# A change to a kernel

A Trainium2 kernel in Tile for eight cores. Each change is traced through the code before it is run; then its result is given, and at the end why.

## The inputs

From the reference program:

~~~python
D_MODEL = 2048
BATCH = 1
SEQ = 512
DEPTH = 1
CHUNK = 64
N_BRANCH = 3
EPS = 1e-6
HG_DK = 128
HG_DV = 128
HG_WIDTH = D_MODEL // 2
HG_HEADS = HG_WIDTH // HG_DK
HG_VWIDTH = HG_HEADS * HG_DV
S5_WIDTH = D_MODEL // 2
S5_GROUP = 16
S5_GROUPS = S5_WIDTH // S5_GROUP
S5_STATE = 64
FOX_DH = 128
FOX_WIDTH = D_MODEL // 2
FOX_HEADS = FOX_WIDTH // FOX_DH
Q_BLOCK = 128
IN_SIZES = (HG_WIDTH, HG_WIDTH, HG_VWIDTH, HG_VWIDTH,
            S5_WIDTH, S5_WIDTH,
            FOX_WIDTH, FOX_WIDTH, FOX_WIDTH, FOX_HEADS, FOX_WIDTH,
            N_BRANCH * D_MODEL)
IN_WIDTH = sum(IN_SIZES)
kernel_name = 'hybrid_hgrn2_s5_fox_gated_merge'
_drawn_inputs = setup_float32
def setup_float32(seed: int = 0) -> dict:
    key = jax.random.key(0)
    ks = jax.random.split(key, 24)
    f32 = jnp.float32
    nrm = lambda k, shape, s: jax.random.normal(k, shape, f32) * s
    n_idx = jnp.arange(S5_STATE, dtype=f32)
    return {
        'x': nrm(ks[0], (BATCH, SEQ, D_MODEL), 1.0),
        'norm_g': 1.0 + nrm(ks[1], (DEPTH, D_MODEL), 0.02),
        'w_in': nrm(ks[2], (DEPTH, D_MODEL, IN_WIDTH), D_MODEL ** -0.5),
        'b_gate': nrm(ks[3], (DEPTH, N_BRANCH * D_MODEL), 0.02),
        'fox_bf': jax.random.uniform(ks[4], (DEPTH, FOX_HEADS), f32, 1.0, 4.0),
        'hg_lb': nrm(ks[5], (DEPTH, HG_WIDTH), 0.1),
        'hg_norm_g': 1.0 + nrm(ks[6], (DEPTH, HG_VWIDTH), 0.02),
        's5_a_re': -0.5 + nrm(ks[7], (DEPTH, S5_GROUPS, S5_STATE), 0.01),
        's5_a_im': math.pi * n_idx + nrm(ks[8], (DEPTH, S5_GROUPS, S5_STATE), 0.01),
        's5_log_dt': jax.random.uniform(ks[9], (DEPTH, S5_GROUPS), f32, math.log(1e-3), math.log(1e-1)),
        's5_b_re': nrm(ks[10], (DEPTH, S5_GROUPS, S5_STATE, S5_GROUP), (2 * S5_GROUP) ** -0.5),
        's5_b_im': nrm(ks[11], (DEPTH, S5_GROUPS, S5_STATE, S5_GROUP), (2 * S5_GROUP) ** -0.5),
        's5_c_re': nrm(ks[12], (DEPTH, S5_GROUPS, S5_GROUP, S5_STATE), (2 * S5_STATE) ** -0.5),
        's5_c_im': nrm(ks[13], (DEPTH, S5_GROUPS, S5_GROUP, S5_STATE), (2 * S5_STATE) ** -0.5),
        's5_d': nrm(ks[14], (DEPTH, S5_WIDTH), 1.0),
        's5_w_glu': nrm(ks[15], (DEPTH, S5_WIDTH, 2 * S5_WIDTH), S5_WIDTH ** -0.5),
        'w_br_a': nrm(ks[16], (DEPTH, HG_VWIDTH, D_MODEL), HG_VWIDTH ** -0.5),
        'w_br_b': nrm(ks[17], (DEPTH, S5_WIDTH, D_MODEL), S5_WIDTH ** -0.5),
        'w_br_c': nrm(ks[18], (DEPTH, FOX_WIDTH, D_MODEL), FOX_WIDTH ** -0.5),
        'w_out': nrm(ks[19], (DEPTH, D_MODEL, D_MODEL), D_MODEL ** -0.5),
        'final_g': 1.0 + nrm(ks[20], (D_MODEL,), 0.02),
    }
def setup_float32(seed=0):
    import zlib
    import numpy as np
    out = dict(_drawn_inputs(seed))
    spreads = {}
    factors = {'norm_g': 3.586,
     'b_gate': 8.0,
     'hg_norm_g': 24.294,
     's5_a_re': 64.0,
     's5_a_im': 64.0,
     's5_log_dt': 64.0,
     's5_b_re': 64.0,
     's5_b_im': 64.0,
     's5_c_re': 64.0,
     's5_c_im': 64.0,
     'final_g': 8.252}
    for name, (base, spread) in spreads.items():
        noise = np.random.default_rng([zlib.crc32(name.encode()), seed]).standard_normal(out[name].shape)
        drawn = base * np.exp(spread * noise) if base else spread * noise
        out[name] = __import__('jax').numpy.asarray(drawn.astype(out[name].dtype))
    for name, factor in factors.items():
        out[name] = (out[name] * factor).astype(out[name].dtype)
    return out
def setup_inputs():
    return {k: jnp.asarray(v).astype(jnp.bfloat16) for k, v in setup_float32(0).items()}
~~~

## The kernel

This version passes the check below. Parts that the changes do not touch are left out, as marked.

~~~python
import math
import ml_dtypes
import numpy as np
import concourse.tile as tile
from concourse import bass, mybir
from concourse.libnrt import PhysicalAddress
from concourse.replica_groups import get_dma_mask_from_physical, logical_to_physical_core_id
BF = mybir.dt.bfloat16
F32 = mybir.dt.float32
I32 = mybir.dt.int32
ACT = mybir.ActivationFunctionType
OP = mybir.AluOpType
AX = mybir.AxisListType
D = 2048
T = 512
KC = 16
L = 4
NCH = T // L
NK = L + 1 + NCH
EPS = 1e-6
OFF = dict(hq=0, hf=1024, hi=2048, hgate=3072, su=4096, sgate=5120, fq=6144, fk=7168, fv=8192, ff=9216,
           fgate=9224, mg=10248)
GROUP = [list(range(8))]
MAGIC = 12582912.0
LEVELS = (256, 128, 64, 32, 16, 8, 4, 2, 1)
def input_shard_spec():
    ax = ("core_a", "core_b", "hbm")
    return {
        "x": (None, None, ax),
        "norm_g": (None, ax),
        "hg_norm_g": (None, ax),
        "fox_bf": (None, ax),
        "s5_a_re": (None, ax, None),
        "s5_a_im": (None, ax, None),
        "s5_log_dt": (None, ax),
        "s5_b_re": (None, ax, None, None),
        "s5_b_im": (None, ax, None, None),
# ... lines 38 to 45 left out
def _constants():
    p = np.arange(128)
    ident = np.eye(128)
    negtri = (p[:, None] <= p[None, :]).astype(np.float64)
    maskneg = np.where(p[None, :] > p[:, None], -1e30, 0.0)
    lm = np.zeros((128, 6, 32))
    sl = p % 32
    tl = np.arange(32)
    for n, b in enumerate((16, 8, 4, 2, 1)):
        same = (sl[:, None] // (2 * b)) == (tl[None, :] // (2 * b))
        lm[:, n] = same & ((sl[:, None] // b) % 2 == 0) & ((tl[None, :] // b) % 2 == 1)
    lm[:, 5] = sl[:, None] == tl[None, :]
    bmask = (p[:, None] // 32) == np.arange(4)[None, :]
    kk = np.broadcast_to(np.concatenate([np.arange(L + 1), L * np.arange(NCH)])[None, :], (128, NK))
    glm = np.stack([((p // 16) % 2) == 0, ((p // 16) % 2) == 1], 1)
    return np.concatenate([ident, negtri, maskneg, lm.reshape(128, 192), bmask, kk, glm], 1).astype(ml_dtypes.bfloat16)
def kernel(tc, ins, outs):
    nc = tc.nc
    V, S, G, PE = nc.vector, nc.scalar, nc.gpsimd, nc.tensor
    out = outs[0]
    x = ins["x"][0]
    w_in = ins["w_in"][0].rearrange("(k p) n -> p k n", p=128)
    consts = _constants()
    ctab = nc.inline_tensor(consts, name="ctab")
    with tc.tile_pool(name="sb", bufs=1) as sb, tc.tile_pool(name="wk", bufs=2) as wk, \
            tc.tile_pool(name="ps", bufs=1, space=bass.MemoryType.PSUM) as pp:
        def acc(shape=(128, 512), dt=F32):
            return pp.tile(list(shape), dt, name="acc", tag="acc", bufs=4)
        def mix(shape=(128, 512), dt=F32):
            return pp.tile(list(shape), dt, name="mix", tag="mix", bufs=4)
        def t(shape, dt=F32, name=None, tag=None):
            return sb.tile(list(shape), dt, name=name, tag=tag or name)
        xs = t((128, 4, 256), BF, "xs")
        nc.sync.dma_start(out=xs[:], in_=x.rearrange("(a p) d -> p a d", p=128))
        cst = t((128, consts.shape[1]), BF, "cst")
        S.dma_start(out=cst[:, 0:128], in_=ctab[:, 0:128])
        identb = cst[:, 0:128]
        mneg = cst[:, 256:384]
        lmask = cst[:, 384:576].rearrange("p (l t) -> p l t", l=6)
        bmask = cst[:, 576:580]
        kk_c = cst[:, 580:580 + NK]
        glm = cst[:, 580 + NK:582 + NK]
        rown = t((2, 128), BF, "rown")
        S.dma_start(out=rown[:], in_=ins["norm_g"].rearrange("o (k p) -> (o k) p", p=128))
        S.dma_start(out=cst[:, 128:], in_=ctab[:, 128:])
        rows = t((8, 128), BF, "rows")
        G.dma_start(out=rows[0:4, :], in_=ins["s5_a_re"].rearrange("o (i g) p -> (o i) (g p)", g=2))
        G.dma_start(out=rows[4:8, :], in_=ins["s5_a_im"].rearrange("o (i g) p -> (o i) (g p)", g=2))
        ldt4 = t((4, 2), BF, "ldt4")
        G.dma_start(out=ldt4[:], in_=ins["s5_log_dt"].rearrange("o (i g) -> (o i) g", g=2))
        rowm = t((2, 128), BF, "rowm")
        bB = t((128, 2, 4, 16), BF, "bB")
        cM = t((128, 2, 64), BF, "cM")
        cN = t((128, 2, 2, 64), BF, "cN")
        for r, nm in enumerate(("re", "im")):
            G.dma_start(out=cM[:, r, :], in_=ins["s5_c_" + nm].rearrange("o g c p -> (o g c) p"))
        foxb = t((128, 1), BF, "foxb")
        pid = nc.sync.partition_id()
        Wt = {}
        def wload(name, seg, width, extra=0, into=None, ks=slice(0, KC)):
            w = into if into is not None else t((128, KC, width), BF, "W" + name)[:]
            off = OFF[seg] + extra
            nc.sync.dma_start(out=w[:, ks, :], in_=w_in[:, ks, bass.ds(pid * width + off, width)])
            Wt[name] = w
        W1 = t((128, KC, 128), BF, "W1", "slS")
        M0 = t((128, KC, 256), BF, "M0", "slC")
        for j in range(2):
            wload("mg0", "mg", 256, into=M0[:], ks=slice(8 * j, 8 * j + 8, 2))
        ntri = t((128, 512), BF, "ntri")
        V.memset(ntri[:], 1.0)
        onesb = t((128, 128), BF, "onesb")
        V.memset(onesb[:], 1.0)
        ones = t((128, 1), F32, "ones")
        V.memset(ones[:], 1.0)
# ... lines 120 to 134 left out
        V.memset(S32[:], 0.0)
        warm = mix()
        def warmup(n):
            for _ in range(n):
                PE.matmul(warm[:], lhsT=onesb[:], rhs=ntri[:], start=True, stop=True)
        def rsqrt(dst, src, scale):
            S.activation(dst, src, ACT.Abs_reciprocal_sqrt, scale=scale, bias=epsc[:, 0:1])
        xT = t((128, 2, 8, 520), BF, "xT")
        xm = t((128, 2, 520), BF, "xm")
        pcn = t((128, 2), F32, "pcn")
        ssq = t((128, 4), F32, "ssq")
        first = [acc() for _ in range(3)]
        firstw = [W1[:], M0[:, :, 0:128], M0[:, :, 128:256]]
        def xk(k):
            return xT[:, k % 2, k // 2, 0:512]
        def xpiece(kh, th):
            lo, hi = 256 * th, 256 * th + 256 + (8 if (kh, th) == (1, 1) else 0)
            ev = xT[:, kh, :, lo:hi]
            with tc.collective(replica_groups=GROUP, shared_outs=[ev], sems=1, stream="x%d%d" % (kh, th)) as cc:
                (recv,) = cc.sems
                inc = cc.remote_dma_broadcast_einops(ev, xm[:, kh, lo:hi], remote_sem=recv, repeat="R p f -> S p R f")
                cc.wait_inc(recv, inc, acquire=[ev])
        def fproj(kh, th, ns):
            cs = slice(256 * th, 256 * th + 256)
            for n in ns:
                for r in range(8):
                    PE.matmul(first[n][:, cs], lhsT=firstw[n][:, 2 * r + kh, :], rhs=xT[:, kh, r, cs],
                              start=(kh == 0 and th == 0 and r == 0), stop=(kh == 1 and r == 7), skip_group_check=True)
        with tc.manual_schedule(engines={mybir.EngineType.PE, mybir.EngineType.Activation, mybir.EngineType.DVE}):
            warmup(7)
            pTn = mix((128, 2), BF)
            PE.transpose(pTn[:], rown[:], identb[0:2, 0:2])
            V.tensor_copy(out=pcn[:], in_=pTn[:])
            for kh in range(2):
                p = mix((128, 512), BF)
                for a in range(4):
                    PE.transpose(p[:, 128 * a:128 * a + 128], xs[:, a, 128 * kh:128 * kh + 128], identb)
                for th in range(2):
                    cs = slice(256 * th, 256 * th + 256)
                    V.tensor_scalar(xm[:, kh, cs], p[:, cs], pcn[:, kh:kh + 1], None, op0=OP.mult)
                    if (kh, th) == (0, 0):
                        V.tensor_copy(out=M0[:, 1:2, 0:1], in_=xm[:, 0:1, 0:1])
                        for j in range(2):
                            wload("mg0", "mg", 256, into=M0[:], ks=slice(8 * j + 1, 8 * j + 8, 2))
            for a in range(4):
                junk = wk.tile([128, 256], BF, name="junk", tag="junk", bufs=1)
                S.activation(junk[:], xs[:, a, :], ACT.Square, accum_out=ssq[:, a:a + 1])
            S.dma_start(out=rowm[0:1, :], in_=ins["s5_d"][:, :])
            S.dma_start(out=rowm[1:2, :], in_=ins["hg_norm_g"][:, :])
            S.dma_start(out=foxb[:], in_=ins["fox_bf"][:, :].to_broadcast([128, 1]))
            V.tensor_copy(out=xm[:, 1, 512:516], in_=ssq[:])
            V.tensor_tensor(xm[:, 1, 516:520], ssq[:], xm[:, 1, 512:516], op=OP.subtract)
            for kh in range(2):
                for th in range(2):
                    xpiece(kh, th)
            pT = mix((128, 8), BF)
            PE.transpose(pT[:], rows[:], identb[0:8, 0:8])
            pc = t((128, 8), F32, "pc")
            V.tensor_copy(out=pc[:], in_=pT[:])
            ar, ai = pc[:, 0:4], pc[:, 4:8]
            warmup(3)
            ldr = t((4, 2, 64), BF, "ldr")
            V.tensor_copy(out=ldr[:], in_=ldt4[:].unsqueeze(2).to_broadcast([4, 2, 64]))
            pT2 = mix((128, 4), BF)
            PE.transpose(pT2[:], ldr[:].rearrange("a g p -> a (g p)"), identb[0:4, 0:4])
            dt_ = t((128, 4), F32, "dt")
            ldc = t((128, 4), F32, "ldc")
            V.tensor_copy(out=ldc[:], in_=pT2[:])
            S.activation(dt_[:], ldc[:], ACT.Exp)
            sm = t((128, 12, 4), F32, "sm")
            thn, tmp, tmp2, den = [sm[:, i, :] for i in range(4)]
            V.scalar_tensor_tensor(thn, ai, 1.0 / (2.0 * math.pi), dt_[:], op0=OP.mult, op1=OP.mult)
            V.tensor_tensor(tmp, ar, dt_[:], op=OP.mult)
            V.tensor_scalar(tmp2, thn, MAGIC, -MAGIC, op0=OP.add, op1=OP.add)
            V.tensor_tensor(thn, thn, tmp2, op=OP.subtract)
            mk = t((128, 4, L + 1), F32, "mk")
            V.tensor_tensor(mk[:], tmp.unsqueeze(2).to_broadcast([128, 4, L + 1]),
                            kk_c[:, 0:L + 1].unsqueeze(1).to_broadcast([128, 4, L + 1]), op=OP.mult)
            S.activation(mk[:], mk[:], ACT.Exp)
            V.tensor_copy(out=W1[:, 0:1, 0:1], in_=xm[:, 0:1, 0:1])
            for j in range(4):
                wload("su", "su", 128, into=W1[:], ks=slice(4 * j, 4 * j + 4))
            for r, nm in enumerate(("re", "im")):
                nc.sync.dma_start(out=bB[:, r], in_=ins["s5_b_" + nm].rearrange("o (i g) p c -> (o g p) i c", g=2))
            W2 = t((128, 2, KC, 128), BF, "W2", "slH")
            for j in range(2):
                wload("hf", "hf", 128, into=W2[:, 0], ks=slice(8 * j, 8 * j + 8))
            wload("hq", "hq", 128, into=W2[:, 1])
            rowb = t((6, 128), BF, "rowb")
            for b in range(3):
                nc.sync.dma_start(out=rowb[2 * b:2 * b + 2, :], in_=ins["b_gate"][0, bass.ds(
                    pid * 256 + 2048 * b, 256)].rearrange("(k p) -> k p", p=128))
            wv = t((128, KC, 257), BF, "Wv", "slD")
            nc.sync.dma_start(out=wv[:, :, 0:128], in_=w_in[:, :, bass.ds(pid * 128 + OFF["hi"], 128)])
            nc.sync.dma_start(out=wv[:, :, 128:256], in_=w_in[:, :, bass.ds(pid * 128 + OFF["fv"], 128)])
            with nc.allow_non_contiguous_dma(reason="one forget-gate column"):
                nc.sync.dma_start(out=wv[:, :, 256:257], in_=w_in[:, :, bass.ds(pid + OFF["ff"], 1)])
            slB = t((128, 2, KC, 128), BF, "slB1", "slB")
            wload("fk", "fk", 128, into=slB[:, 0])
            wload("fq", "fq", 128, into=slB[:, 1])
            wload("hgate", "hgate", 128)
            wload("sgate", "sgate", 128)
            wload("fgate", "fgate", 128)
            mg12 = t((128, 2, KC, 256), BF, "mg12", "xn")
            wload("mg1", "mg", 256, 2048, into=mg12[:, 0])
            wload("mg2", "mg", 256, 4096, into=mg12[:, 1])
            wab = t((128, 2, 8, 256), BF, "wab", "slC")
            wbr = [wab[:, 0], wab[:, 1], t((128, 8, 256), BF, "wbrc", "slS")[:]]
            for nm, w in zip("abc", wbr):
                nc.sync.dma_start(out=w, in_=ins["w_br_" + nm][0].rearrange("(k p) n -> p k n", p=128))
            wout = t((128, KC, 256), BF, "wout", "slD")
            nc.sync.dma_start(out=wout[:], in_=ins["w_out"][0].rearrange("(k p) n -> p k n", p=128))
            wglu = t((128, 8, 2, 128), BF, "wglu", "slH")
            gl_v = ins["s5_w_glu"][0].rearrange("(k p) n -> p k n", p=128)
            for h in range(2):
                nc.sync.dma_start(out=wglu[:, :, h, :], in_=gl_v[:, :, bass.ds(pid * 128 + 1024 * h, 128)])
            fg = t((128, 256), BF, "fg")
            nc.sync.dma_start(out=fg[:], in_=ins["final_g"][bass.ds(pid * 256, 256)].partition_broadcast(128))
            ang = t((128, 4, NK), F32, "ang", "AB")
            angr = t((128, 4, NK), F32, "angr", "VY")
            V.tensor_tensor(ang[:], thn.unsqueeze(2).to_broadcast([128, 4, NK]),
                            kk_c.unsqueeze(1).to_broadcast([128, 4, NK]), op=OP.mult)
            V.tensor_scalar(angr[:], ang[:], MAGIC, -MAGIC, op0=OP.add, op1=OP.add)
            V.tensor_tensor(ang[:], ang[:], angr[:], op=OP.subtract)
            CS = t((128, 2, 4, NK), F32, "CS")
            cosT, sinT = CS[:, 0, :, L + 1:], CS[:, 1, :, L + 1:]
            warmup(4)
            sq2 = sm[:, 4:6, :]
            aa = pc[:].rearrange("p (r i) -> p r i", r=2)
            V.tensor_tensor(sq2, aa, aa, op=OP.mult)
            V.tensor_tensor(den, sq2[:, 0], sq2[:, 1], op=OP.add)
            V.reciprocal(den, den)
            fproj(0, 0, (1, 2))
            glmf = t((128, 2), F32, "glmf")
            V.tensor_copy(out=glmf[:], in_=glm)
            CT = t((128, 3, 128), F32, "CT")
            for r in range(2):
                for gl in range(2):
                    V.tensor_scalar(cN[:, r, gl, :], cM[:, r, :], glmf[:, gl:gl + 1], None, op0=OP.mult)
            S.activation(angr[:], ang[:], ACT.Abs)
            S.activation(CS[:, 1], ang[:], ACT.Sin, scale=2.0 * math.pi)
            S.activation(CS[:, 0], angr[:], ACT.Sin, scale=-2.0 * math.pi, bias=epsc[:, 1:2])
            fproj(0, 1, (1, 2))
            for r in range(2):
                p = mix((128, 128), BF)
                PE.transpose(p[:], cN[:, r].rearrange("p g q -> p (g q)"), identb)
                V.tensor_copy(out=CT[:, r, :], in_=p[:])
                if r == 0:
                    V.tensor_scalar(CT[:, 2, :], p[:], -1.0, None, op0=OP.mult)
# ... lines 284 to 286 left out
            nr = sm[:, 6:8, :]
            V.tensor_tensor(nr, pw[:, :, 1, :], c10[:], op=OP.subtract)
            za, zb, zz = sm[:, 8:10, :], sm[:, 10:12, :], t((128, 2, 4), F32, "zz")
            V.tensor_tensor(za, nr, ar.unsqueeze(1).to_broadcast([128, 2, 4]), op=OP.mult)
            V.tensor_tensor(zb, nr, ai.unsqueeze(1).to_broadcast([128, 2, 4]), op=OP.mult)
            V.tensor_tensor(zz[:, 0], za[:, 0], zb[:, 1], op=OP.add)
            V.tensor_tensor(zz[:, 1], za[:, 1], zb[:, 0], op=OP.subtract)
            V.tensor_tensor(zz[:], zz[:], den.unsqueeze(1).to_broadcast([128, 2, 4]), op=OP.mult)
            rho_t = t((128, 4, NCH), F32, "rho")
# ... lines 296 to 299 left out
            bt2 = t((128, 2, 4, 16), F32, "bt2")
            V.tensor_tensor(bt[:], bB[:], zz[:, 0].unsqueeze(1).unsqueeze(3).to_broadcast([128, 2, 4, 16]), op=OP.mult)
            V.tensor_tensor(bt2[:], bB[:], zz[:, 1].unsqueeze(1).unsqueeze(3).to_broadcast([128, 2, 4, 16]), op=OP.mult)
            for gl in range(2):
                q = slice(64 * gl, 64 * gl + 64)
                V.tensor_tensor(BBp[q, 0, :, gl, :], bt[q, 0], bt2[q, 1], op=OP.subtract)
                V.tensor_tensor(BBp[q, 1, :, gl, :], bt[q, 1], bt2[q, 0], op=OP.add)
            fproj(1, 0, (1, 2))
            fproj(1, 1, (1, 2))
            ss = t((128, 4), F32, "ss")
            V.tensor_reduce(ss[:], xT[:, 1, :, 512:520].rearrange("p r (h a) -> p a r h", h=2), axis=AX.XY, op=OP.add)
            rx = t((128, 4), F32, "rx")
            rsqrt(rx[:], ss[:], 1.0 / D)
            rxb = t((128, 2, 4), BF, "rxb")
            V.tensor_copy(out=rxb[:, 0], in_=rx[:])
            V.tensor_tensor(rxb[:, 1], rx[:], rxb[:, 0], op=OP.subtract)
            dgs = [t((128, 4, 128), BF, "dg%d" % h, ("f2", "f0")[h]) for h in range(2)]
            for h in range(2):
                V.tensor_tensor(dgs[h][:], identb.unsqueeze(1).to_broadcast([128, 4, 128]),
                                rxb[:, h].unsqueeze(2).to_broadcast([128, 4, 128]), op=OP.mult)
        def powers(E, o, nk, terms, op, bufs):
            ab = []
            for n, (src, pr) in enumerate(terms):
                a = t((128, nk, 128), F32, "pwa", bufs[n])[:]
                E.tensor_tensor(a.rearrange("p k (i c) -> p k i c", i=4),
                                src.rearrange("p (i c) -> p i c", i=4).unsqueeze(1).to_broadcast([128, nk, 4, 32]),
                                pw[:, pr, 0:nk, :].unsqueeze(3).to_broadcast([128, nk, 4, 32]), op=OP.mult)
                ab.append(a)
            E.tensor_tensor(o, ab[0], ab[1], op=op)
        pcm = t((128, 2), F32, "pcm")
        ghg = t((128, 1), F32, "ghg")
        d_col = pcm[:, 0:1]
        B_re, B_im = [BBp[:, r].rearrange("p i g c -> p (i g c)") for r in range(2)]
        C_re, C_im, C_ren = [CT[:, n, :] for n in range(3)]
        Wk = t((128, L, 2, 128), BF, "Wk")
        Gk = t((128, 2, L + 1, 128), BF, "Gk")
        powers(G, Gk[:, 1], L + 1, [(C_ren, 1), (C_im, 0)], OP.subtract, ("Ml", "yall"))
        powers(V, Wk[:, :, 0, :], L, [(B_re, 0), (B_im, 1)], OP.subtract, ("f0", "f1"))
        powers(V, Wk[:, :, 1, :], L, [(B_re, 1), (B_im, 0)], OP.add, ("f0", "f1"))
        powers(V, Gk[:, 0], L + 1, [(C_re, 0), (C_im, 1)], OP.subtract, ("AB", "VY"))
        Gri = lambda r, ks, cs: Gk[:, r, ks, cs]
        BT = t((128, L, 2, 128), BF, "BT")
        rbc = t((128, 512), F32, "rbc")
# ... lines 343 to 351 left out
        G.tensor_copy(out=fbf[:], in_=foxb[:])
# ... lines 353 to 355 left out
        def gather(src, name, tag):
            src = src[:].rearrange("p m c -> p (m c)") if len(src.shape) == 3 else src[:]
            ev = t((128, 8, src.shape[1]), BF, name, tag)
            with tc.collective(replica_groups=GROUP, shared_outs=[ev[:]], sems=1, stream=name) as cc:
                (recv,) = cc.sems
                inc = cc.remote_dma_broadcast_einops(ev[:], src, remote_sem=recv, repeat="R p f -> S p R f")
                cc.wait_inc(recv, inc, acquire=[ev[:]])
            return ev
        def scaled(dst):
            def f(p):
                V.tensor_tensor(dst, p[:], rbc[:], op=OP.mult)
            return f
        def silu2(name):
            def f(p):
                z = wk.tile([128, 512], BF, name="z", tag="zg")
                V.tensor_tensor(z[:], p[:], rbc[:], op=OP.mult)
                th = wk.tile([128, 512], BF, name="th", tag="th")
                S.activation(th[:], z[:], ACT.Tanh, scale=0.5)
                o = t((128, 512), BF, "sl" + name)
                V.scalar_tensor_tensor(o[:], th[:], 1.0, z[:], op0=OP.add, op1=OP.mult)
                sil[name] = o
            return f
        def tokens(a):
            def f(p):
                S.activation(tn[:, a, :], p[:, 0:256], ACT.Copy, scale=rx[:, a:a + 1])
                S.activation(lsg[:, a:a + 1], p[:, 256:257], ACT.Identity, scale=rx[:, a:a + 1], bias=fbf[:])
            return f
        def feature(name, post, col=0):
            p = acc()
            for k in range(KC):
                PE.matmul(p[:], lhsT=Wt[name][:, k, col:col + 128], rhs=xk(k), start=(k == 0), stop=(k == KC - 1))
                if k == KC - 1:
                    post(p)
                yield
        def token(a):
            p = acc((128, 257))
            for k in range(KC):
                PE.matmul(p[:], lhsT=xk(k)[:, 128 * a:128 * a + 128], rhs=wv[:, k, :], start=(k == 0), stop=(k == KC - 1))
                if k == KC - 1:
                    tokens(a)(p)
                yield
        glp = []
        def glu(h):
            p = acc()
            for k in range(8):
                PE.matmul(p[:], lhsT=wglu[:, k, h, :], rhs=yall[:, k, :], start=(k == 0), stop=(k == 7))
                if k == 7:
                    glp.append(p)
                yield
        def stream():
            yield from feature("hf", scaled(zf[:]))
            yield from feature("hq", scaled(hq[:]))
# ... lines 408 to 417 left out
            for m in range(2):
                yield from feature("mg2", scaled(gth[:, 2, m, :]), 128 * m)
        todo = stream()
        def fill(n):
            for _ in range(n):
                next(todo)
        def gate_tanh(b):
            for m in range(2):
                S.activation(gth[:, b, m, :], gth[:, b, m, :], ACT.Tanh, scale=0.5, bias=bgh[:, 2 * b + m:2 * b + m + 1])
        def columns():
            pTm = mix((128, 2), BF)
            PE.transpose(pTm[:], rowm[:], identb[0:2, 0:2])
            V.tensor_copy(out=pcm[:], in_=pTm[:])
            V.tensor_scalar(ghg[:], pcm[:, 1:2], 0.5, None, op0=OP.mult)
        def b_turn(ks):
            for k in ks:
                p = mix((128, 2, 128), BF)
                for r in range(2):
                    PE.transpose(p[:, r, :], Wk[:, k, r, :], identb)
                S.copy(out=BT[:, k], in_=p[:])
        def conv_kernel():
            kp = mix((128, L, 32))
            for r in range(2):
                for i in range(4):
                    PE.matmul(kp[32 * i:32 * i + 32, :, :], lhsT=Wk[:, 0, r, 32 * i:32 * i + 32],
                              rhs=Gri(r, slice(0, L), slice(32 * i, 32 * i + 32)), start=(r == 0), stop=(r == 1),
                              tile_position=(0, 32 * i))
            for i in range(4):
                S.copy(out=Kb[32 * i:32 * i + 32, :, 32 * i:32 * i + 32], in_=kp[32 * i:32 * i + 32, :, :])
            V.scalar_tensor_tensor(Kb[:, 0, :], identb, d_col, Kb[:, 0, :], op0=OP.mult, op1=OP.add)
        AB = t((128, 2, 2, 4, NCH), F32, "AB")
        def states():
            wp = [mix((128, 2, NCH)) for _ in range(4)]
            for r in range(2):
                for s in range(L):
                    for i in range(4):
                        q = slice(32 * i, 32 * i + 32)
                        PE.matmul(wp[i][:, r, :], lhsT=BT[q, L - 1 - s, r, :], rhs=uv[q, :, s], start=(s == 0),
                                  stop=(s == L - 1), tile_position=(32 * i, 0))
            for i in range(4):
                for n, tab in enumerate((cosT, sinT)):
                    V.tensor_tensor(AB[:, n, :, i, :], wp[i][:], tab[:, i, :].unsqueeze(1).to_broadcast([128, 2, NCH]), op=OP.mult)
        sm6 = t((128, 6, 4, 32), BF, "sm6")
        def small_levels(half):
            p = mix((128, 3, 4, 32))
            for l in range(3):
                lv = 3 * half + l
                for j in range(4):
                    for h in range(4):
                        o = 128 * j + 32 * h
                        a_ = Ml[:, 4 + lv, o:o + 32] if lv < 5 else hk[:, o:o + 32]
                        b_ = Ml[:, 4 + lv, o:o + 32] if lv < 5 else hq[:, o:o + 32]
                        PE.matmul(p[32 * h:32 * h + 32, l, j, :], lhsT=a_, rhs=b_, start=True, stop=True,
# ... lines 471 to 474 left out
        def score(a):
# ... lines 476 to 480 left out
            sc = wk.tile([128, 512], F32, name="fsc", tag="f2k", bufs=5)
            V.scalar_tensor_tensor(sc[:, 0:n], p[:, 0:n], 128.0 ** -0.5, negc[:, 0:n], op0=OP.mult, op1=OP.add)
            st = wk.tile([128, 4], F32, name="fst", tag="fst")
            V.tensor_reduce(st[:, 0:1], sc[:, 0:n], axis=AX.X, op=OP.max, negate=True)
            pr = wk.tile([128, 512], BF, name="fpr", tag="fpr")
# ... lines 486 to 489 left out
        def turn(a):
            pr = fpr[a]
            p2 = mix((128, 4, 128), BF)
            for j in range(a + 1):
                PE.transpose(p2[:, j, :], pr[:, 128 * j:128 * j + 128], identb)
            V.tensor_copy(out=PT[:, 0:a + 1, 128 * a:128 * a + 128], in_=p2[:, 0:a + 1, :])
        with tc.manual_schedule(engines={mybir.EngineType.PE}):
# ... lines 497 to 520 left out
            VY = t((128, 2, 2, 4, NCH), F32, "VY")
# ... lines 522 to 537 left out
            NL = len(LEVELS)
            Ml = t((128, NL, 512), BF, "Ml")
            for n, b in enumerate(LEVELS):
                view = lambda ap: ap.rearrange("p (n two b) -> p n two b", two=2, b=b)
                Dl = wk.tile([128, 512], F32, name="Dl", tag="f2k", bufs=5)
                El = wk.tile([128, 512], BF, name="El", tag="El", bufs=2)
                cv, dv, ev, mv = view(cum[:]), view(Dl[:]), view(El[:]), view(Ml[:, n, :])
                ref = cv[:, :, 0, b - 1:b].to_broadcast([128, T // (2 * b), b])
                E = G if b in (128, 32, 8) else V
                E.tensor_tensor(dv[:, :, 1, :], cv[:, :, 1, :], ref, op=OP.subtract)
                E.tensor_tensor(dv[:, :, 0, :], ref, cv[:, :, 0, :], op=OP.subtract)
                S.activation(El[:], Dl[:], ACT.Exp, scale=-1.0)
                V.tensor_tensor(mv[:, :, 1, :], view(hq[:])[:, :, 1, :], ev[:, :, 1, :], op=OP.mult)
                V.tensor_tensor(mv[:, :, 0, :], view(hk[:])[:, :, 0, :], ev[:, :, 0, :], op=OP.mult)
            fill(32)
            S.activation(lsg[:], lsg[:], ACT.Softplus, scale=-1.0)
            fill(16)
            Sc = t((128, 3, 512), BF, "Sc", "BT")
            G.memset(Sc[:, 0, 0:128], 0.0)
            yp = mix((128, 512))
            ypv = yp[:].rearrange("p (j s) -> p j s", s=L)
            for tau in range(L):
                PE.matmul(ypv[:, :, tau:L], lhsT=Kb[:, tau, :], rhs=uv[:, :, 0:L - tau], start=(tau == 0), stop=False,
                          skip_group_check=True)
            fill(4)
            for s in range(L):
                for r in range(2):
                    for i in range(4):
                        PE.matmul(ypv[32 * i:32 * i + 32, :, s], lhsT=Gri(r, s + 1, slice(32 * i, 32 * i + 32)),
                                  rhs=Xs[:, r, i, :], start=False, stop=(r == 1), tile_position=(0, 32 * i),
                                  skip_group_check=True)
            y2 = t((128, 512), BF, "y2")
            S.activation(y2[:], yp[:], ACT.Gelu_apprx_tanh)
# ... lines 571 to 573 left out
            llo = t((128, 4), BF, "llo")
            V.tensor_copy(out=lhi[:], in_=lsg[:])
            V.tensor_tensor(llo[:], lsg[:], lhi[:], op=OP.subtract)
            lb = t((128, 2, 4, 128), BF, "lb")
            V.tensor_copy(out=lb[:, 0], in_=lhi[:].unsqueeze(2).to_broadcast([128, 4, 128]))
            V.tensor_copy(out=lb[:, 1], in_=llo[:].unsqueeze(2).to_broadcast([128, 4, 128]))
            V.tensor_copy(out=ntri[:, 0:128], in_=cst[:, 128:256])
            fill(4)
            cp = mix()
            for j in range(4):
                for hl in range(2):
                    PE.matmul(cp[:, 128 * j:512], lhsT=lb[:, hl, j, :], rhs=ntri[:, 0:512 - 128 * j],
                              start=(j == 0 and hl == 0), stop=(j == 3 and hl == 1), skip_group_check=True)
            negc = t((128, 512), F32, "negc", "f2")
            S.copy(out=negc[:], in_=cp[:])
            PT = t((128, 4, 512), BF, "PT", "CS")
            fill(4)
            p = mix()
            PE.matmul(p[:, 128:256], lhsT=Ml[:, 1, 0:128], rhs=Ml[:, 1, 128:256], start=True, stop=True)
            PE.matmul(p[:, 256:512], lhsT=Ml[:, 0, 0:128], rhs=Ml[:, 0, 256:512], start=True, stop=True)
            S.copy(out=Sc[:, 0, 128:512], in_=p[:, 128:512])
            p = mix()
            PE.matmul(p[:, 256:512], lhsT=Ml[:, 0, 128:256], rhs=Ml[:, 0, 256:512], start=True, stop=True)
            PE.matmul(p[:, 0:128], lhsT=Ml[:, 1, 256:384], rhs=Ml[:, 1, 384:512], start=True, stop=True)
            S.copy(out=Sc[:, 1, 256:512], in_=p[:, 256:512])
            S.copy(out=Sc[:, 2, 384:512], in_=p[:, 0:128])
            fill(4)
            p = mix()
            for j in range(4):
                o = 128 * j
                PE.matmul(p[0:64, 64 * j:64 * j + 64], lhsT=Ml[:, 2, o:o + 64], rhs=Ml[:, 2, o + 64:o + 128],
                          start=True, stop=True, tile_position=(0, 0))
            S.copy(out=S64[0:64].rearrange("p j c -> p (j c)"), in_=p[0:64, 0:256])
            fill(2)
            p = mix()
            for j in range(4):
                for h in range(2):
                    o = 128 * j + 64 * h
                    PE.matmul(p[64 * h:64 * h + 32, 32 * j:32 * j + 32], lhsT=Ml[:, 3, o:o + 32], rhs=Ml[:, 3, o + 32:o + 64],
                              start=True, stop=True, tile_position=(0, 64 * h))
            for h in range(2):
                S.copy(out=S32[64 * h:64 * h + 32, :, h, :],
# ... lines 616 to 697 left out
        def branch(n):
            o = 128 * n
            parts = []
            for b in range(3):
# ... lines 702 to 706 left out
                g = wk.tile([128, 2, 128], F32, name="gg", tag="f2k", bufs=5)
# ... lines 708 to 714 left out
        def outproj(a):
            p = mix((128, 256))
            for r in range(8):
                for m in range(2):
                    PE.matmul(p[:], lhsT=mall[a][:, r, 128 * m:128 * m + 128], rhs=wout[:, 2 * r + m, :],
                              start=(r == 0 and m == 0), stop=(r == 7 and m == 1))
            pos.append(p)
# ... lines 722 to 727 left out
        def evac(a):
            res = wk.tile([128, 256], F32, name="res", tag="res")
            V.scalar_tensor_tensor(res[:], pos[a][:], 0.5, xs[:, a, :], op0=OP.mult, op1=OP.add)
            junk = wk.tile([128, 256], BF, name="junk", tag="junk", bufs=1)
# ... lines 732 to 734 left out
            with tc.collective(replica_groups=GROUP, shared_outs=[ev], sems=1, stream="fin%d" % a) as cc:
                (recv,) = cc.sems
                for arm in tc.SwitchCoreId([mybir.EngineType.Pool], n=128):
# ... lines 738 to 743 left out
                    if me == 0:
                        cc.wait_inc(recv, sum(m.bit_count() for m in masks), acquire=[ev])
        def norm(a, halves=(0, 1)):
            ev, o = fin[:, a], of[:, a]
            if 0 in halves:
                V.tensor_reduce(fst[:, a, 0:1], ev[:, :, 128:129].bitcast(F32), axis=AX.XY, op=OP.add)
                rsqrt(fst[:, a, 1:2], fst[:, a, 0:1], 1.0 / D)
            for h in halves:
                rs = slice(4 * h, 4 * h + 4)
                V.tensor_scalar(o[:, rs], ev[:, rs, 0:128].bitcast(BF), fst[:, a, 1:2], None, op0=OP.mult)
                nc.sync.dma_start(out=out[0, 128 * a:128 * a + 128, 1024 * h:1024 * h + 1024],
                                  in_=o[:, rs].rearrange("p r f -> p (r f)"))
# ... lines 756 to 775 left out
~~~

## The check

Each version is built for the chip and then run in the instruction-level simulator with its race detector on. The run must end, and the outputs must be finite and agree with the reference within bounds. A version can fail by a data race, a semaphore race, a deadlock, NaN or inf, wrong values, a read of memory that it has not written, or a refusal by the build. The simulator fills memory that was never written with NaN and refuses most reads of bytes that still belong to an earlier tile. Tile gives a tile its slot at its first write; tiles of one tag take their slots in the order in which the code first writes them, while other ready work may be reordered; a deadlock over slots is found when the kernel is built. The race detector takes semaphore waits and drains, with what follows from them, as order. Queue order serves between TensorE's matmuls and transposes, except in the row-tile case below; on another engine it does not order a compute instruction's write after an earlier compute instruction's read, whatever the distance. It also counts as data races, when nothing orders them, two engines on one PSUM bank and 32-partition quadrant, reads included; two matmuls from different row tiles of one tiling mode into one bank and quadrant; and two Pool instructions in which different Q7 cores both read or both write the same 16 partitions, the cores being counted from each operand's start partition. A wait on an engine's compute instruction covers its earlier compute instructions. Most reads of SBUF or PSUM bytes last written under another tensor's name are refused, padding included.

## Change 1, to the kernel above

~~~diff
--- before.py
+++ after.py
@@ -58,7 +58,7 @@
     bmask = (p[:, None] // 32) == np.arange(4)[None, :]
     kk = np.broadcast_to(np.concatenate([np.arange(L + 1), L * np.arange(NCH)])[None, :], (128, NK))
     glm = np.stack([((p // 16) % 2) == 0, ((p // 16) % 2) == 1], 1)
-    return np.concatenate([ident, negtri, maskneg, lm.reshape(128, 192), bmask, kk, glm], 1).astype(ml_dtypes.bfloat16)
+    return np.concatenate([ident, kk, glm, negtri, maskneg, lm.reshape(128, 192), bmask], 1).astype(ml_dtypes.bfloat16)
 def kernel(tc, ins, outs):
     nc = tc.nc
     V, S, G, PE = nc.vector, nc.scalar, nc.gpsimd, nc.tensor
@@ -80,23 +80,27 @@
         cst = t((128, consts.shape[1]), BF, "cst")
         S.dma_start(out=cst[:, 0:128], in_=ctab[:, 0:128])
         identb = cst[:, 0:128]
-        mneg = cst[:, 256:384]
-        lmask = cst[:, 384:576].rearrange("p (l t) -> p l t", l=6)
-        bmask = cst[:, 576:580]
-        kk_c = cst[:, 580:580 + NK]
-        glm = cst[:, 580 + NK:582 + NK]
+        kk_c = cst[:, 128:128 + NK]
+        glm = cst[:, 128 + NK:130 + NK]
+        c0 = 130 + NK
+        mtri = cst[:, c0:c0 + 128]
+        mneg = cst[:, c0 + 128:c0 + 256]
+        lmask = cst[:, c0 + 256:c0 + 448].rearrange("p (l t) -> p l t", l=6)
+        bmask = cst[:, c0 + 448:c0 + 452]
         rown = t((2, 128), BF, "rown")
         S.dma_start(out=rown[:], in_=ins["norm_g"].rearrange("o (k p) -> (o k) p", p=128))
-        S.dma_start(out=cst[:, 128:], in_=ctab[:, 128:])
+        bB = t((128, 2, 4, 16), BF, "bB")
+        for r, nm in enumerate(("re", "im")):
+            S.dma_start(out=bB[:, r], in_=ins["s5_b_" + nm].rearrange("o (i g) p c -> (o g p) i c", g=2))
         rows = t((8, 128), BF, "rows")
-        G.dma_start(out=rows[0:4, :], in_=ins["s5_a_re"].rearrange("o (i g) p -> (o i) (g p)", g=2))
-        G.dma_start(out=rows[4:8, :], in_=ins["s5_a_im"].rearrange("o (i g) p -> (o i) (g p)", g=2))
+        S.dma_start(out=rows[0:4, :], in_=ins["s5_a_re"].rearrange("o (i g) p -> (o i) (g p)", g=2))
+        S.dma_start(out=rows[4:8, :], in_=ins["s5_a_im"].rearrange("o (i g) p -> (o i) (g p)", g=2))
         ldt4 = t((4, 2), BF, "ldt4")
-        G.dma_start(out=ldt4[:], in_=ins["s5_log_dt"].rearrange("o (i g) -> (o i) g", g=2))
+        S.dma_start(out=ldt4[:], in_=ins["s5_log_dt"].rearrange("o (i g) -> (o i) g", g=2))
         rowm = t((2, 128), BF, "rowm")
-        bB = t((128, 2, 4, 16), BF, "bB")
         cM = t((128, 2, 64), BF, "cM")
         cN = t((128, 2, 2, 64), BF, "cN")
+        G.dma_start(out=cst[:, 128:c0], in_=ctab[:, 128:c0])
         for r, nm in enumerate(("re", "im")):
             G.dma_start(out=cM[:, r, :], in_=ins["s5_c_" + nm].rearrange("o g c p -> (o g c) p"))
         foxb = t((128, 1), BF, "foxb")
@@ -109,8 +113,8 @@
             Wt[name] = w
         W1 = t((128, KC, 128), BF, "W1", "slS")
         M0 = t((128, KC, 256), BF, "M0", "slC")
-        for j in range(2):
-            wload("mg0", "mg", 256, into=M0[:], ks=slice(8 * j, 8 * j + 8, 2))
+        for kh, j in ((0, 0), (0, 1), (1, 0)):
+            wload("mg0", "mg", 256, into=M0[:], ks=slice(8 * j + kh, 8 * j + 8, 2))
         ntri = t((128, 512), BF, "ntri")
         V.memset(ntri[:], 1.0)
         onesb = t((128, 128), BF, "onesb")
@@ -147,19 +151,27 @@
         firstw = [W1[:], M0[:, :, 0:128], M0[:, :, 128:256]]
         def xk(k):
             return xT[:, k % 2, k // 2, 0:512]
-        def xpiece(kh, th):
-            lo, hi = 256 * th, 256 * th + 256 + (8 if (kh, th) == (1, 1) else 0)
+        pcm = t((128, 2), F32, "pcm")
+        ghg = t((128, 1), F32, "ghg")
+        d_col = pcm[:, 0:1]
+        def columns():
+            pTm = mix((128, 2), BF)
+            PE.transpose(pTm[:], rowm[:], identb[0:2, 0:2])
+            V.tensor_copy(out=pcm[:], in_=pTm[:])
+            V.tensor_scalar(ghg[:], pcm[:, 1:2], 0.5, None, op0=OP.mult)
+        pieces = [(0, 0, 128), (0, 128, 256), (0, 256, 512), (1, 0, 256), (1, 256, 512)]
+        def xpiece(kh, lo, hi):
+            hi += 8 if (kh, hi) == (1, 512) else 0
             ev = xT[:, kh, :, lo:hi]
-            with tc.collective(replica_groups=GROUP, shared_outs=[ev], sems=1, stream="x%d%d" % (kh, th)) as cc:
+            with tc.collective(replica_groups=GROUP, shared_outs=[ev], sems=1, stream="x%d%d" % (kh, lo)) as cc:
                 (recv,) = cc.sems
                 inc = cc.remote_dma_broadcast_einops(ev, xm[:, kh, lo:hi], remote_sem=recv, repeat="R p f -> S p R f")
                 cc.wait_inc(recv, inc, acquire=[ev])
-        def fproj(kh, th, ns):
-            cs = slice(256 * th, 256 * th + 256)
-            for n in ns:
+        def fproj(kh, lo, hi):
+            for n in (1, 2):
                 for r in range(8):
-                    PE.matmul(first[n][:, cs], lhsT=firstw[n][:, 2 * r + kh, :], rhs=xT[:, kh, r, cs],
-                              start=(kh == 0 and th == 0 and r == 0), stop=(kh == 1 and r == 7), skip_group_check=True)
+                    PE.matmul(first[n][:, lo:hi], lhsT=firstw[n][:, 2 * r + kh, :], rhs=xT[:, kh, r, lo:hi],
+                              start=(kh == 0 and lo == 0 and r == 0), stop=(kh == 1 and r == 7), skip_group_check=True)
         with tc.manual_schedule(engines={mybir.EngineType.PE, mybir.EngineType.Activation, mybir.EngineType.DVE}):
             warmup(7)
             pTn = mix((128, 2), BF)
@@ -169,13 +181,12 @@
                 p = mix((128, 512), BF)
                 for a in range(4):
                     PE.transpose(p[:, 128 * a:128 * a + 128], xs[:, a, 128 * kh:128 * kh + 128], identb)
-                for th in range(2):
-                    cs = slice(256 * th, 256 * th + 256)
-                    V.tensor_scalar(xm[:, kh, cs], p[:, cs], pcn[:, kh:kh + 1], None, op0=OP.mult)
-                    if (kh, th) == (0, 0):
-                        V.tensor_copy(out=M0[:, 1:2, 0:1], in_=xm[:, 0:1, 0:1])
-                        for j in range(2):
-                            wload("mg0", "mg", 256, into=M0[:], ks=slice(8 * j + 1, 8 * j + 8, 2))
+                for k_, lo, hi in pieces:
+                    if k_ == kh:
+                        V.tensor_scalar(xm[:, kh, lo:hi], p[:, lo:hi], pcn[:, kh:kh + 1], None, op0=OP.mult)
+                        if kh == 0 and lo == 0:
+                            V.tensor_copy(out=M0[:, 9:10, 0:1], in_=xm[:, 0:1, 0:1])
+                            wload("mg0", "mg", 256, into=M0[:], ks=slice(9, 16, 2))
             for a in range(4):
                 junk = wk.tile([128, 256], BF, name="junk", tag="junk", bufs=1)
                 S.activation(junk[:], xs[:, a, :], ACT.Square, accum_out=ssq[:, a:a + 1])
@@ -184,15 +195,17 @@
             S.dma_start(out=foxb[:], in_=ins["fox_bf"][:, :].to_broadcast([128, 1]))
             V.tensor_copy(out=xm[:, 1, 512:516], in_=ssq[:])
             V.tensor_tensor(xm[:, 1, 516:520], ssq[:], xm[:, 1, 512:516], op=OP.subtract)
-            for kh in range(2):
-                for th in range(2):
-                    xpiece(kh, th)
+            for piece in pieces:
+                xpiece(*piece)
+            V.tensor_copy(out=W1[:, 0:1, 0:1], in_=xm[:, 0:1, 0:1])
+            V.tensor_copy(out=cst[:, c0:c0 + 1], in_=identb[:, 0:1])
+            warmup(6)
+            fproj(*pieces[0])
             pT = mix((128, 8), BF)
             PE.transpose(pT[:], rows[:], identb[0:8, 0:8])
             pc = t((128, 8), F32, "pc")
             V.tensor_copy(out=pc[:], in_=pT[:])
             ar, ai = pc[:, 0:4], pc[:, 4:8]
-            warmup(3)
             ldr = t((4, 2, 64), BF, "ldr")
             V.tensor_copy(out=ldr[:], in_=ldt4[:].unsqueeze(2).to_broadcast([4, 2, 64]))
             pT2 = mix((128, 4), BF)
@@ -211,11 +224,9 @@
             V.tensor_tensor(mk[:], tmp.unsqueeze(2).to_broadcast([128, 4, L + 1]),
                             kk_c[:, 0:L + 1].unsqueeze(1).to_broadcast([128, 4, L + 1]), op=OP.mult)
             S.activation(mk[:], mk[:], ACT.Exp)
-            V.tensor_copy(out=W1[:, 0:1, 0:1], in_=xm[:, 0:1, 0:1])
             for j in range(4):
                 wload("su", "su", 128, into=W1[:], ks=slice(4 * j, 4 * j + 4))
-            for r, nm in enumerate(("re", "im")):
-                nc.sync.dma_start(out=bB[:, r], in_=ins["s5_b_" + nm].rearrange("o (i g) p c -> (o g p) i c", g=2))
+            nc.sync.dma_start(out=cst[:, c0:], in_=ctab[:, c0:])
             W2 = t((128, 2, KC, 128), BF, "W2", "slH")
             for j in range(2):
                 wload("hf", "hf", 128, into=W2[:, 0], ks=slice(8 * j, 8 * j + 8))
@@ -258,13 +269,12 @@
             V.tensor_tensor(ang[:], ang[:], angr[:], op=OP.subtract)
             CS = t((128, 2, 4, NK), F32, "CS")
             cosT, sinT = CS[:, 0, :, L + 1:], CS[:, 1, :, L + 1:]
-            warmup(4)
             sq2 = sm[:, 4:6, :]
             aa = pc[:].rearrange("p (r i) -> p r i", r=2)
             V.tensor_tensor(sq2, aa, aa, op=OP.mult)
             V.tensor_tensor(den, sq2[:, 0], sq2[:, 1], op=OP.add)
             V.reciprocal(den, den)
-            fproj(0, 0, (1, 2))
+            fproj(*pieces[1])
             glmf = t((128, 2), F32, "glmf")
             V.tensor_copy(out=glmf[:], in_=glm)
             CT = t((128, 3, 128), F32, "CT")
@@ -274,7 +284,7 @@
             S.activation(angr[:], ang[:], ACT.Abs)
             S.activation(CS[:, 1], ang[:], ACT.Sin, scale=2.0 * math.pi)
             S.activation(CS[:, 0], angr[:], ACT.Sin, scale=-2.0 * math.pi, bias=epsc[:, 1:2])
-            fproj(0, 1, (1, 2))
+            fproj(*pieces[2])
             for r in range(2):
                 p = mix((128, 128), BF)
                 PE.transpose(p[:], cN[:, r].rearrange("p g q -> p (g q)"), identb)
@@ -304,8 +314,8 @@
                 q = slice(64 * gl, 64 * gl + 64)
                 V.tensor_tensor(BBp[q, 0, :, gl, :], bt[q, 0], bt2[q, 1], op=OP.subtract)
                 V.tensor_tensor(BBp[q, 1, :, gl, :], bt[q, 1], bt2[q, 0], op=OP.add)
-            fproj(1, 0, (1, 2))
-            fproj(1, 1, (1, 2))
+            fproj(*pieces[3])
+            fproj(*pieces[4])
             ss = t((128, 4), F32, "ss")
             V.tensor_reduce(ss[:], xT[:, 1, :, 512:520].rearrange("p r (h a) -> p a r h", h=2), axis=AX.XY, op=OP.add)
             rx = t((128, 4), F32, "rx")
@@ -317,6 +327,7 @@
             for h in range(2):
                 V.tensor_tensor(dgs[h][:], identb.unsqueeze(1).to_broadcast([128, 4, 128]),
                                 rxb[:, h].unsqueeze(2).to_broadcast([128, 4, 128]), op=OP.mult)
+            V.tensor_copy(out=ntri[:, 0:128], in_=mtri)
         def powers(E, o, nk, terms, op, bufs):
             ab = []
             for n, (src, pr) in enumerate(terms):
@@ -326,9 +337,6 @@
                                 pw[:, pr, 0:nk, :].unsqueeze(3).to_broadcast([128, nk, 4, 32]), op=OP.mult)
                 ab.append(a)
             E.tensor_tensor(o, ab[0], ab[1], op=op)
-        pcm = t((128, 2), F32, "pcm")
-        ghg = t((128, 1), F32, "ghg")
-        d_col = pcm[:, 0:1]
         B_re, B_im = [BBp[:, r].rearrange("p i g c -> p (i g c)") for r in range(2)]
         C_re, C_im, C_ren = [CT[:, n, :] for n in range(3)]
         Wk = t((128, L, 2, 128), BF, "Wk")
@@ -424,11 +432,6 @@
         def gate_tanh(b):
             for m in range(2):
                 S.activation(gth[:, b, m, :], gth[:, b, m, :], ACT.Tanh, scale=0.5, bias=bgh[:, 2 * b + m:2 * b + m + 1])
-        def columns():
-            pTm = mix((128, 2), BF)
-            PE.transpose(pTm[:], rowm[:], identb[0:2, 0:2])
-            V.tensor_copy(out=pcm[:], in_=pTm[:])
-            V.tensor_scalar(ghg[:], pcm[:, 1:2], 0.5, None, op0=OP.mult)
         def b_turn(ks):
             for k in ks:
                 p = mix((128, 2, 128), BF)
@@ -577,7 +580,6 @@
             lb = t((128, 2, 4, 128), BF, "lb")
             V.tensor_copy(out=lb[:, 0], in_=lhi[:].unsqueeze(2).to_broadcast([128, 4, 128]))
             V.tensor_copy(out=lb[:, 1], in_=llo[:].unsqueeze(2).to_broadcast([128, 4, 128]))
-            V.tensor_copy(out=ntri[:, 0:128], in_=cst[:, 128:256])
             fill(4)
             cp = mix()
             for j in range(4):
~~~

### Trace

1. Hunks in order.
 - `_constants`: columns become ident, kk, glm, negtri, maskneg, lm, bmask.
 - Views: new `c0`, `mtri`; `mneg`, `lmask`, `bmask`, `kk_c`, `glm` re-sliced. The `cst[:, 128:]` load splits into a Pool DMA of `128:c0` and a later SP DMA of `c0:`. `bB`, `rows`, `ldt4` loads move to ACT.
 - M0: three early `wload`s, with one gated on `xm`.
 - `pcm`, `ghg`, `d_col`, `columns` are defined earlier; x exchange becomes five pieces; `fproj` takes `(kh, lo, hi)`.
 - `xm` loop over `pieces`; gate column is now `M0[:, 9:10, 0:1]`.
 - `W1` gate copy moves up; new `cst[:, c0:c0+1]` gate copy; `warmup(6)` and `fproj(*pieces[0])` precede `pT`; `warmup(3)` and `warmup(4)` go.
 - SP: the two `bB` loads leave, the `cst[:, c0:]` load enters.
 - Remaining `fproj` calls use pieces 1 to 4.
 - `ntri[:, 0:128]` copy moves to the end of the first manual block.

2. Do the views match the table? L = 4, NCH = 128, so NK = 133. Ident is 0:128, kk 128:261, glm 261:263. `c0 = 130 + NK` is 263. Then negtri is 263:391, maskneg 391:519, lm 519:711, bmask 711:715. The views give `mtri` 263:391, `mneg` 391:519, `lmask` 519:711, `bmask` 711:715. The total of 715 equals the old 580+133+2. Column 263 starts at byte 526, which is odd in elements but 2-byte aligned; the Trainium skill's SBUF page asks only for a multiple of the element size. The layout agrees.

3. Who writes each part of `cst` before it is read? `identb` comes from the ACT DMA of 0:128, as before. `kk_c` is first read on the printed lines by the `mk` product and `glm` by `V.tensor_copy(out=glmf[:], in_=glm)`; both follow `G.dma_start(out=cst[:, 128:c0], ...)` in the code, so Tile adds the wait. The tail's printed reader is `in_=mtri`, after `nc.sync.dma_start(out=cst[:, c0:], in_=ctab[:, c0:])`. Readers of `mneg`, `lmask` and `bmask` lie in omitted lines; the only omitted stretches before the SP DMA are 38 to 45 and 120 to 134, whose contents are not printed.

4. Is the gate write to `cst[:, c0:c0+1]` safe? VectorE writes column 263 from `identb[:, 0:1]`, then the SP DMA overwrites columns 263:715. The write-after-write is tracked, and the DMA waits. The Pool DMA stops at column 262, so it does not write column 263. Column 263 ends holding negtri's first column. The value is right in the end.

5. Is M0 whole? `(0,0)` loads 0,2,4,6; `(0,1)` loads 8,10,12,14; `(1,0)` loads 1,3,5,7; the gated load `slice(9, 16, 2)` takes 9,11,13,15. All 16 are present. The gate writes k = 9, column 0, which only that later load covers, and its source `xm[:, 0:1, 0:1]` is written one line earlier by the piece (0, 0, 128). The condition `kh == 0 and lo == 0` is true once. Every row is loaded once.

6. Do the pieces cover xm and xT? For kh = 0: 0:128, 128:256, 256:512. For kh = 1: 0:256, 256:512. `hi += 8 if (kh, hi) == (1, 512) else 0` extends only the last to 520, carrying the two halves of `ssq`, which VectorE has written to 512:520 before the sends. `xm[:, 0, 512:520]` is neither written nor sent, and the `ss` reduction reads only `xT[:, 1, :, 512:520]`. Stream names are x00, x0128, x0256, x10, x1256, all distinct, and each has its own `recv`. Destinations are disjoint column ranges, and in `fproj` each matmul reads exactly one acquired range. No wait can be met by another piece's increments, since each collective owns one semaphore.

7. PSUM accumulation. `first[1]` and `first[2]` each own a bank. Trip one, piece (0,0,128), r = 0: `start` true, clearing the bank's bits and writing 0:128; r = 1..7 add there. Piece (0,128,256), r = 0: `start` false because lo = 128; the bits at these columns are clear, so it overwrites, and r = 1..7 add. Piece (0,256,512) does the same. Pieces (1,0,256) and (1,256,512) find all bits set and add. Each column gets 16 contributions. The PSUM page states that one `first_mm` covers the whole 2 KiB bank and that later matmuls overwrite where bits are clear. Could the interposed matmuls disturb the bits? `warm`, `pT`, `pT2` and the CT transposes are in `mix` tiles, so other banks. The sums are complete.

8. Can the earlier `fproj(*pieces[0])` deadlock? PE blocks on piece 0 from eight cores and on M0's even rows. Those rows have ungated loads on SP. Each core's piece depends on `xm` from VectorE, which depends on `pTn` and the first four transposes, all earlier on PE. Behind PE stand `pT`, then VectorE's `pc`, but the two gate copies that SP needs come before `pc` in VectorE order. They read only `xm` and `identb`. ACT's Square ops need only `xs`. The last piece's `ssq` needs ACT and VectorE work placed earlier. The Pool's printed DMAs before the sends have no producer on PE. No cycle appears.

9. Does `mix` still have slots? `warm`, `pTn` and two `p` tiles fill four. `pT` is fifth in first-write order and can take the slot of `pTn`, whose last reader is the `pcn` copy, already earlier on VectorE. The last printed warmup now precedes `pT`, so `warm` is held for less time, not more. For `acc`, `first[1]` is still written before `first[2]`. Slots suffice.

10. Moved loads. `bB`, `rows`, `ldt4` keep their APs; ACT issues plain HWDGE copies without a cast. They are read later under the same tiles: `rows` by `pT`, `ldt4` by `ldr`, `bB` by `bt`. `rown` precedes its transpose as before. No ordering is lost, because Tile waits on each DMA.

11. Does the early `ntri` copy change a reader? Printed readers of `ntri` are the warmups, whose result nothing printed reads, and the `cp` matmuls, which need negtri in 0:128 and ones beyond. The copy is after the printed warmups, and Tile orders VectorE's write after their reads. Its `mtri` source waits on the SP tail load, which depends only on earlier work. An omitted reader wanting 512 ones between the two positions would differ, but a separate `ones` tile exists and no such reader is printed.

12. Renamed and moved definitions. `pcm` and `ghg` keep shape and dtype, and take slots at first write inside `columns`, whose call is in an omitted line. `rowm` is still filled by ACT DMAs in the first block. `fproj` lost its `ns` argument; every printed call is converted, while the work on `first[0]` lies in omitted lines the diff leaves untouched. Space barely changes: no tile is added.

13. Weighing. No certain fault was found. The riskiest new access is the late tail of `cst`, closed by the tracked SP DMA before `in_=mtri`; next is the split accumulation, closed by `start=(kh == 0 and lo == 0 and r == 0)`. The remaining doubt is an unseen reader of `ntri` or of the constants' tail. The forecast is a pass.

Verdict before the run: it passes the check (chance of passing: 85 in 100).

### Result

The version passed the check.

## Why change 1 passed

A near version read memory that it had not written, or went out of bounds:

~~~text
concourse.bass_interp.WorkerFailure: Worker process crashed during simulation: 1 (exit code 1), 2 (exit code 1), 3 (exit code 1), 4 (exit code 1), 5 (exit code 1), 6 (exit code 1), 7 (exit code 1), 8 (exit code 1)
Worker 1 raised RuntimeError: Attempt to read data for sbuf tensor xT_154 (id: 28) accessed memory that's uninitialized
(The other workers' errors are in this exception's `raised`, and on stderr.)
~~~

From that version to this one:

~~~diff
--- before.py
+++ after.py
@@ -194,4 +194,10 @@
             S.dma_start(out=rowm[1:2, :], in_=ins["hg_norm_g"][:, :])
             S.dma_start(out=foxb[:], in_=ins["fox_bf"][:, :].to_broadcast([128, 1]))
+            V.tensor_copy(out=xm[:, 1, 512:516], in_=ssq[:])
+            V.tensor_tensor(xm[:, 1, 516:520], ssq[:], xm[:, 1, 512:516], op=OP.subtract)
+            for piece in pieces:
+                xpiece(*piece)
+            V.tensor_copy(out=W1[:, 0:1, 0:1], in_=xm[:, 0:1, 0:1])
+            V.tensor_copy(out=cst[:, c0:c0 + 1], in_=identb[:, 0:1])
             warmup(6)
             fproj(*pieces[0])
@@ -205,10 +211,4 @@
             pT2 = mix((128, 4), BF)
             PE.transpose(pT2[:], ldr[:].rearrange("a g p -> a (g p)"), identb[0:4, 0:4])
-            V.tensor_copy(out=xm[:, 1, 512:516], in_=ssq[:])
-            V.tensor_tensor(xm[:, 1, 516:520], ssq[:], xm[:, 1, 512:516], op=OP.subtract)
-            for piece in pieces:
-                xpiece(*piece)
-            V.tensor_copy(out=W1[:, 0:1, 0:1], in_=xm[:, 0:1, 0:1])
-            V.tensor_copy(out=cst[:, c0:c0 + 1], in_=identb[:, 0:1])
             dt_ = t((128, 4), F32, "dt")
             ldc = t((128, 4), F32, "ldc")
~~~

The easiest place to break is the first projection, moved to an early position. In `fproj(*pieces[0])` the matmuls read `rhs=xT[:, kh, r, lo:hi]`, that is `xT[:, 0, r, 0:128]` for r = 0 to 7. Those bytes come only from the broadcast in `xpiece(0, 0, 128)`. A reader is held only through `cc.wait_inc(recv, inc, acquire=[ev])`: by the tools' rule this executes nothing itself, and makes later accesses of `ev` wait for the count, not earlier ones. So the code order of the two calls decides.

Here `for piece in pieces:` with `xpiece(*piece)` stands before `warmup(6)` and `fproj(*pieces[0])`, and the matmuls wait for the arrivals. The near version called `fproj(*pieces[0])` first and put the `xpiece` loop only after the transpose into `pT2`. At that point nothing had written or acquired `xT`, so no wait could be attached. All eight workers stopped, and worker 1's message names `xT_154` as "uninitialized". It names no instruction; the reader is likely the first matmul of that `fproj`.

The later calls follow the loop in both versions. Accumulation also holds: one `start` at lo = 0, then overwriting where the bits are clear, as the PSUM page states.

On a chip. No chip run of this version is shown, and a pass in the simulator leaves that open.

The trace in hindsight. The forecast was right. Step 6 decided it, with "each matmul reads exactly one acquired range", and step 8 placed the first `fproj` behind the arrival of piece 0. Neither said outright that the `xpiece` loop must precede `fproj(*pieces[0])` in the code, which is what the near run shows. Steps 3, 11 and 12 left omitted readers of the constants, of `ntri` and of `first[0]` open; the pass settles those for the simulator.

To carry over. When a consumer of a collective's destination is moved earlier, check that the call declaring `wait_inc(..., acquire=[ev])` for exactly its columns still stands before it in the code, because only later accesses wait.
